# A change to a kernel

A Trainium2 kernel in raw Bass. Each change is traced through the code before it is run; then its result is given, and at the end why.

## The inputs

From the reference program:

~~~python
D_MODEL = 1024
BATCH = 1
SEQ = 256
DEPTH = 1
D_MIX = D_MODEL
ATTN_WIDTH = D_MIX // 2
HGRN_WIDTH = D_MIX - ATTN_WIDTH
ATTN_HEAD_DIM = 64
N_Q_HEADS = ATTN_WIDTH // ATTN_HEAD_DIM
N_KV_HEADS = 2
KV_WIDTH = N_KV_HEADS * ATTN_HEAD_DIM
WINDOW = 128
ATTN_BLOCK = 128
HGRN_HEAD_DIM = 128
N_HGRN_HEADS = HGRN_WIDTH // HGRN_HEAD_DIM
HGRN_CHUNK = 64
N_EXPERTS = 32
TOP_K = 4
D_EXPERT = D_MODEL
SWIGLU_LIMIT = 7.0
SWIGLU_ALPHA = 1.702
LN_EPS = 1e-5
RMS_EPS = 1e-6
DEEPNORM_ALPHA = (2.0 * DEPTH) ** 0.25
DEEPNORM_BETA = (8.0 * DEPTH) ** -0.25
IN_WIDTHS = (ATTN_WIDTH, KV_WIDTH, KV_WIDTH, HGRN_WIDTH, HGRN_WIDTH, HGRN_WIDTH, HGRN_WIDTH, HGRN_WIDTH)
IN_COLS = sum(IN_WIDTHS)
IN_SPLITS = tuple(int(c) for c in np.cumsum(IN_WIDTHS)[:-1])
kernel_name = 'hymba_swa_hgrn2_moe_encoder'
_drawn_inputs = setup_inputs
def setup_inputs(seed: int = 0) -> dict:
    key = jax.random.key(seed)
    ks = jax.random.split(key, 20)
    f32 = jnp.float32
    nrm = lambda k, shape, sc: jax.random.normal(k, shape, f32) * sc
    col_scale = jnp.concatenate([
        jnp.full((w,), sc, f32) for w, sc in zip(
            IN_WIDTHS, (1.0, 1.0, DEEPNORM_BETA, 1.0, DEEPNORM_BETA, 1.0, 1.0, 1.0))])
    return {
        'x': nrm(ks[0], (BATCH, SEQ, D_MODEL), 1.0),
        'emb_ln_g': 1.0 + nrm(ks[1], (D_MODEL,), 0.02),
        'emb_ln_b': nrm(ks[2], (D_MODEL,), 0.02),
        'w_in': nrm(ks[3], (DEPTH, D_MODEL, IN_COLS), D_MODEL ** -0.5) * col_scale,
        'attn_sink': nrm(ks[4], (DEPTH, N_Q_HEADS), 0.5),
        'hgrn_lb_logits': nrm(ks[5], (2, DEPTH + 1, HGRN_WIDTH), 0.1),
        'hgrn_norm_g': 1.0 + nrm(ks[6], (DEPTH, HGRN_WIDTH), 0.02),
        'w_out': nrm(ks[7], (DEPTH, D_MIX, D_MODEL), D_MIX ** -0.5 * DEEPNORM_BETA),
        'ln1_g': 1.0 + nrm(ks[8], (DEPTH, D_MODEL), 0.02),
        'ln1_b': nrm(ks[9], (DEPTH, D_MODEL), 0.02),
        'w_router': nrm(ks[10], (DEPTH, D_MODEL, N_EXPERTS), D_MODEL ** -0.5),
        'b_router': nrm(ks[11], (DEPTH, N_EXPERTS), 0.01),
        'w_up': nrm(ks[12], (DEPTH, N_EXPERTS, D_MODEL, 2 * D_EXPERT), D_MODEL ** -0.5),
        'b_up': nrm(ks[13], (DEPTH, N_EXPERTS, 2 * D_EXPERT), 0.01),
        'w_down': nrm(ks[14], (DEPTH, N_EXPERTS, D_EXPERT, D_MODEL), D_EXPERT ** -0.5 * DEEPNORM_BETA),
        'b_down': nrm(ks[15], (DEPTH, N_EXPERTS, D_MODEL), 0.01),
        'ln2_g': 1.0 + nrm(ks[16], (DEPTH, D_MODEL), 0.02),
        'ln2_b': nrm(ks[17], (DEPTH, D_MODEL), 0.02),
    }
def setup_inputs(seed=0):
    import zlib
    import numpy as np
    out = dict(_drawn_inputs(seed))
    spreads = {}
    factors = {'attn_sink': 4.59,
     'hgrn_norm_g': 4.64,
     'b_router': 2.935,
     'b_up': 8.0,
     'b_down': 8.0,
     'ln2_g': 2.864,
     'ln2_b': 2.874}
    for name, (base, spread) in spreads.items():
        noise = np.random.default_rng([zlib.crc32(name.encode()), seed]).standard_normal(out[name].shape)
        drawn = base * np.exp(spread * noise) if base else spread * noise
        out[name] = __import__('jax').numpy.asarray(drawn.astype(out[name].dtype))
    for name, factor in factors.items():
        out[name] = (out[name] * factor).astype(out[name].dtype)
    return out
~~~

## The kernel

This version passes the check below. Parts that the changes do not touch are left out, as marked.

~~~python
from contextlib import ExitStack
import concourse.bass as bass
# ... lines 3 to 8 stand in the diff
ACT = mybir.ActivationFunctionType
AX_X = mybir.AxisListType.X
P = 128
TOPK = 4
WINDOW = 128
HG_CHUNK = 64
# ... lines 15 to 19 left out
SLOTS = 64
def counted(eng, sem):
    state = {"n": 0}
    def tick(ins):
        state["n"] += 1
        ins.then_inc(sem, 1)
    def settle():
        eng.wait_ge(sem, state["n"])
    def link(ins):
        tick(ins)
        settle()
    return link, tick, settle, state
def encoder_layer(nc, x, emb_ln_g, emb_ln_b, w_in, attn_sink, hgrn_lb_logits, hgrn_norm_g, w_out,
                  ln1_g, ln1_b, w_router, b_router, w_up, b_up, w_down, b_down, ln2_g, ln2_b, out):
    D = x.shape[2]
    KT = D // P
    TT = x.shape[1] // P
    TOK = TT * P
    NE = w_router.shape[2]
    FF = w_down.shape[2]
# ... lines 40 to 44 left out
    NC = TOK // HG_CHUNK
    NPASS = NE + TOK * TOPK // (SLOTS + 1) + 1
    NPASS += NPASS % 2
    UPC, DNC = KT, KT // 2
    CHUNKS = UPC + DNC
    CW = 2 * FF
# ... lines 51 to 54 left out
    UNITS = [(n, h) for n, _, w in GROUPS for h in range(w // 256)]
    UI = {u: i for i, u in enumerate(UNITS)}
    WBUF = 3
    with ExitStack() as ctx:
        def sb(name, shape, dt=F32):
            return ctx.enter_context(nc.sbuf_tensor(name, shape, dt))
        def sem(name):
            return ctx.enter_context(nc.semaphore(name))
        bank = [ctx.enter_context(nc.psum_tensor(f"bank{i}", [P, 512], F32)) for i in range(8)]
        with nc.sbuf_tensor("ring_r", [P, CHUNKS, CW], F32R) as ring_r, \
                nc.sbuf_tensor("wbuf_r", [P, WBUF, 4096], F32R) as wbuf_r, \
                nc.sbuf_tensor("hT_r", [P, KT, TOK], F32R) as hT_r:
            pass
        ring = sb("ring", [P, CHUNKS, CW])
        wbuf = sb("wbuf", [P, WBUF, 4096])
        hT = sb("hT", [P, KT, TOK])
# ... lines 71 to 76 left out
        score = [wide(0), wide(1)]
        probT = [wide(2), wide(3)]
        state = ring[:, 2, :].rearrange("p (d i n) -> p d i n", d=2, i=2)
        state3 = ring[:, 3, 0:1024].rearrange("p (d n) -> p d n", d=2)
# ... lines 81 to 90 stand in the diff
        route = hT[:, :, :].rearrange("p k n -> p (k n)")
        hot = route[:, 0:2 * TT * TOPK * NE].rearrange("p (m t j e) -> p m t j e", m=2, t=TT, j=TOPK)
        pick = route[:, 512:512 + TT * SLOTS].rearrange("p (t n) -> p t n", t=TT)
        gpick = route[:, 640:640 + TT * 2 * SLOTS].rearrange("p (t n) -> p t n", t=TT)
        keyp, gatep = (route[:, o:o + TT * NPASS].rearrange("p (t n) -> p t n", t=TT) for o in (1024, 1152))
        keyT = route[0:NE, 1280:1280 + TOK]
        dlt = route[0:NE, 1536:1536 + 3 * NPASS].rearrange("p (i n) -> p i n", i=3)
        h_high = ring_r[:, 2, :].rearrange("p (k n) -> p k n", k=KT)
# ... lines 99 to 101 left out
        def w_raw(u):
            return wbuf[:, u % WBUF, 0:2048]
        lnp = sb("lnp", [P, 2, D])
        kpad = lnp[:, 0, :].rearrange("p (g o n) -> p g o n", g=NG, o=2)
        catm = sb("cat", [P, TT * D])
        cat = catm[:, :].rearrange("p (t n) -> p t n", t=TT)
        mixa = sb("mixa", [P, 4 * NH * TOK])
# ... lines 109 to 112 left out
        side = [mixa[:, 0:CW], wbuf[:, 1, 0:CW], wbuf[:, 1, CW:2 * CW], mixa[:, CW:2 * CW], catm[:, :]]
        SIDE = CHUNKS - len(side)
        va = sb("va", [P, TT, P])
        ident = sb("ident", [P, P])
# ... lines 117 to 120 left out
        dist = sb("dist", [P, TT, TOK])
        iota_s = sb("iota_s", [P, 2, SLOTS])
# ... lines 123 to 126 left out
        wr = sb("wr", [P, KT, NE])
# ... lines 128 to 130 left out
        embT = sb("embT", [P, 2, KT])
# ... lines 132 to 152 left out
        gate = sb("gate", [P, TT, NE])
        key = sb("key", [P, TT, NE])
        cnt = sb("cnt", [NE, 8])
        esel = sb("esel", [P, NPASS])
# ... lines 157 to 166 stand in the diff
                 "kpT_ready aT_ready S_ready chunk_used picked put_ps gath_done xg_ready xT_ps actT_ps "
                 "scat_done scat_read put_ready xT_ready actT_ready y_ready glu_ready sig_ready act_ready "
                 "acc_ready stored dve_step act_step pool_step tail_step").split()
# ... lines 170 to 173 left out
        chunk_in = [sem(f"chunk_in{i}") for i in range(CHUNKS)]
# ... lines 175 to 193 left out
        def job_is_done(eng, j):
            eng.wait_ge(s["job_done"], J[j] + 1)
# ... lines 196 to 205 left out
        def unit_is_done(eng, name, half=1):
            eng.wait_ge(s["proj_done"], UI[name, half if (name, 1) in UI else 0] + 1)
# ... lines 208 to 216 left out
            return proj_bank(name, c)[:, :].rearrange("p (h n) -> p h n", h=2)
        def chunk_of(d, i):
            return i if d == 0 else NC - 1 - i
# ... lines 220 to 226 stand in the diff
        def load_chunk(sp, e, c, aside=False):
            dst = side[c - SIDE] if aside else ring[:, c, :]
# ... lines 229 to 237 stand in the diff
            for t in range(TT):
                sp.dma_start(X[:, t, :], x_v[:, t, :]).then_inc(s[f"x_in{t}"], 16)
            for u, (name, h) in enumerate(UNITS):
                if u >= WBUF:
                    sp.wait_ge(s["proj_done"], u - WBUF + 1)
# ... lines 243 to 246 left out
                sp.dma_start(w_raw(u).rearrange("p (k n) -> p k n", k=KT),
                             w_in_v[:, :, c0:c0 + 256]).then_inc(win_in[u % WBUF], 16)
            for i in range(2):
                sp.wait_ge(s["proj_done"], len(UNITS) - 2 + i)
                sp.dma_start(wbuf[:, 1 + i, :].rearrange("p (k n) -> p k n", k=4),
                             w_out_v[:, 4 * i:4 * i + 4, :]).then_inc(s["wout_in"], 16)
# ... lines 253 to 262 left out
            sp.wait_ge(s["job_done"], J["o", 1, 0] + 1)
# ... lines 264 to 266 left out
            sp.wait_ge(s["rec_cat"], TT)
            load_chunk(sp, 0, 3)
            load_chunk(sp, 0, SIDE + 3, aside=True)
# ... lines 270 to 277 stand in the diff
            sp.wait_ge(s["x1_ready"], 2 * TT)
            sp.dma_start(lnp[:, 0, :], ln2_g[0].partition_broadcast(P)).then_inc(s["ln2_in"], 16)
            sp.dma_start(lnp[:, 1, :], ln2_b[0].partition_broadcast(P)).then_inc(s["ln2_in"], 16)
            def replaces(p, c):
                sp.wait_ge(s["chunk_used"], p * CHUNKS + c + 1)
# ... lines 283 to 285 left out
            for c in range(SIDE, CHUNKS):
# ... lines 287 to 291 left out
            for c in range(SIDE, CHUNKS):
# ... lines 293 to 298 left out
            npass = sp.value_load(plan[0:1, NPASS:NPASS + 1], min_val=NE, max_val=NPASS - 1)
            with sp.Fori(4, npass) as p:
                e = sp.value_load(plan[0:1, bass.ds(p, 1)], min_val=0, max_val=NE - 1)
                for c in range(CHUNKS):
                    replaces(p - 1, c)
                    load_chunk(sp, e, c)
            for t in range(TT):
                for n in range(2):
                    w = slice(n * D // 2, (n + 1) * D // 2)
# ... lines 308 to 311 left out
        def _(pool):
            link, _, _, _ = counted(pool, s["pool_step"])
            const, _, _, _ = counted(pool, s["consts"])
# ... lines 315 to 317 left out
            link(g.memset(ident[:, :], 0.0))
            const(g.affine_select(out=ident[:, :], in_=ident[:, :], compare_op=ALU.not_equal, fill=1.0, base=0,
# ... lines 320 to 331 left out
            link(g.iota(dist[:, :, :], pattern=[[-P, TT], [1, TOK]], base=0, channel_multiplier=-1,
                        allow_small_or_imprecise_dtypes=True))
            link(g.affine_select(out=dist[:, :, :], in_=dist[:, :, :], compare_op=ALU.is_ge, fill=FAR,
                                 base=WINDOW, pattern=[[P, TT], [-1, TOK]], channel_multiplier=1))
            const(g.affine_select(out=dist[:, :, :], in_=dist[:, :, :], compare_op=ALU.is_ge, fill=-FAR,
                            base=WINDOW, pattern=[[-P, TT], [1, TOK]],
                            channel_multiplier=-1))
            const(g.iota(iota_s[:, :, :], pattern=[[0, 2], [1, SLOTS]], base=0, channel_multiplier=0,
# ... lines 340 to 342 left out
            const(g.memset(esel[:, :], 0.0))
            const(g.memset(putT[:, :], 0.0))
            low, _, _, _ = counted(pool, s["low_ready"])
            padded, _, _, _ = counted(pool, s["pad_ready"])
            for u in range(len(UNITS)):
                high_is_ready(pool, u)
                low(g.tensor_tensor(w_part(u, 0), w_raw(u), w_part(u, 1).bitcast(F32), ALU.subtract))
            for d in range(2):
                job_is_done(pool, ("kpT", d, TT - 1))
                for o in range(2):
                    padded(g.memset(kpt(d, o)[(1 - o) * HG_CHUNK:(2 - o) * HG_CHUNK, :, :], 0.0))
            zero, _, _, _ = counted(pool, s["zeroed"])
# ... lines 355 to 360 stand in the diff
            a = nc.scalar
            link, tick, settle, _ = counted(act, s["act_step"])
            act.dma_start(rows[0:16, :], hgrn_lb_logits.rearrange("d i (h p) -> (d i h) p", p=P)).then_inc(s["rows_in"], 16)
            act.dma_start(rows[16:24, :], emb_ln_g.rearrange("(k p) -> k p", p=P)).then_inc(s["rows_in"], 16)
            act.dma_start(rows[24:32, :], emb_ln_b.rearrange("(k p) -> k p", p=P)).then_inc(s["rows_in"], 16)
            def ln_std(n, t):
                act.wait_ge(s["var_ready"], 2 * n + t + 1)
                a.activation(rstd[:, t:t + 1], mv[:, t, 1:2], ACT.Sqrt, bias=epsc[:, 0:1]).then_inc(s["std_ready"], 1)
            def preload(f):
                link(a.activation(warm[:, :], epsc[:, 0:1], f))
            def turned(kind, t, i):
                job_is_done(act, (kind, t, i))
                read(a.copy(hT[:, 4 * i:4 * i + 4, t * P:(t + 1) * P],
                            job_bank((kind, t, i))[:, :].rearrange("p (k n) -> p k n", k=4)), (kind, t, i))
            act.wait_ge(s["consts"], EPS_CONSTS)
# ... lines 376 to 378 left out
            def high(u):
                act.wait_ge(win_in[u % WBUF], 16 * (u // WBUF + 1))
                a.copy(w_part(u, 1), w_raw(u)).then_inc(s["high_act"], 1)
            high(0)
            act.wait_ge(s["hT_params"], 1)
            for t in range(TT):
                job_is_done(act, ("hT", t, 0))
                for k in range(4):
                    ins = a.activation(hT[:, k, t * P:(t + 1) * P], job_bank(("hT", t, 0))[:, k * P:(k + 1) * P],
                                       ACT.Identity, bias=embT[:, 1, k:k + 1], scale=embT[:, 0, k:k + 1])
                    tick(ins)
                settle()
                read(a.copy(h_high[:, 0:4, t * P:(t + 1) * P], hT[:, 0:4, t * P:(t + 1) * P]), ("hT", t, 0))
# ... lines 392 to 404 left out
            def log_gate(d):
                act.wait_ge(s["logf_ready"], d + 1)
                a.activation(hg[d]["C"], hg[d]["qe"], ACT.Ln).then_inc(s["logf_in"], 1)
            def exps(d):
                act.wait_ge(s["exps_in"], 2 * d + 1)
                a.activation(hg[d]["qrel"], hg[d]["A"], ACT.Exp).then_inc(s["k_ready"], 1)
                a.activation(hg[d]["krel"], hg[d]["A"], ACT.Exp, scale=-1.0).then_inc(s["k_ready"], 1)
                act.wait_ge(s["exps_in"], 2 * d + 2)
                a.activation(hg[d]["kp"], hg[d]["Dl"], ACT.Exp).then_inc(s["k_ready"], 1)
                a.activation(hg[d]["qe"], hg[d]["C"], ACT.Exp).then_inc(s["k_ready"], 1)
            def probs(b):
                act.wait_ge(s["mx_ready"], b + 1)
                for j in range(QPG):
                    sc = score[b % 2][:, j * TOK:(j + 1) * TOK]
                    tick(a.activation(sc, sc, ACT.Exp, bias=nm[:, b % 2, j:j + 1], scale=DH ** -0.5,
# ... lines 420 to 445 left out
            a.copy(tiles_of(q4, 1), pair("qa", 1)).then_inc(proj_read[GI["qa"]], 1)
# ... lines 447 to 470 left out
            def cat_turned(i):
                job_is_done(act, ("catT", i, 0))
                read(a.copy(hT[:, 2 * i:2 * i + 2, :].rearrange("p k n -> p (k n)"), job_bank(("catT", i, 0))[:, :]),
# ... lines 474 to 477 left out
            for t in range(TT):
                job_is_done(act, ("o", t, 0))
                for h in range(NH):
                    w = slice(h * P, (h + 1) * P)
# ... lines 482 to 485 left out
                a.activation(rr[:, t, :], ssq[:, t, :], ACT.Sqrt, bias=epsc[:, 1:2], scale=1.0 / P).then_inc(s["rms_std"], 1)
                if t == 0:
                    job_is_done(act, ("catT", 2, 0))
                    read(a.copy(hT[:, 4:8, 0:P], job_bank(("catT", 2, 0))[:, :].rearrange("p (k n) -> p k n", k=4)),
# ... lines 490 to 497 left out
            for t in range(TT):
                a.activation(g4[:, t, :], m8[:, t, 0:TOPK], ACT.Exp, bias=nm0[:, t:t + 1],
                             accum_out=gs[:, t:t + 1]).then_inc(s["g4_ready"], 1)
            def tokens_in(p):
                act.wait_ge(s["gath_done"], p + 1)
                a.copy(xg, bank[0][:, :]).then_inc(s["xg_ready"], 1)
                act.wait_ge(s["xT_ps"], p + 1)
                a.copy(xT.rearrange("p (c i) s -> p i c s", c=2),
                       bank[1][:, :].rearrange("p (i c s) -> p i c s", i=4, c=2)).then_inc(s["xT_ready"], 1)
            def expert_pass(p, last=False):
                for n in range(2):
                    act.wait_ge(s["glu_ready"], 2 * p + n + 1)
                    w = slice(n * 256, n * 256 + 256)
                    a.activation(sig[:, w], glu[:, w], ACT.Sigmoid, scale=SIG_ALPHA).then_inc(s["sig_ready"], 1)
                if last:
                    preload(ACT.Sqrt)
                act.wait_ge(s["put_ps"], p + 2)
                a.copy(putT[:, :], bank[2][:, 0:TOK]).then_inc(s["put_ready"], 1)
                act.wait_ge(s["actT_ps"], p + 1)
                a.copy(actT, bank[3][:, :]).then_inc(s["actT_ready"], 1)
# ... lines 518 to 531 stand in the diff
                expert_pass(p)
            expert_pass(last_pass, last=True)
            for t in range(TT):
                ln_std(2, t)
        @block.vector
        def _(dve):
            v = nc.vector
            link, tick, settle, vstate = counted(dve, s["dve_step"])
            def norm_stats(src, t):
                for h in range(2):
                    tick(v.bn_stats(st[:, t, h, :], src[:, t, h * 512:(h + 1) * 512]))
# ... lines 543 to 548 left out
            for t in range(TT):
# ... lines 550 to 553 left out
                v.tensor_scalar(X[:, t, :], X[:, t, :], mv[:, t, 0:1], rstd[:, t:t + 1], ALU.subtract,
                                ALU.mult).then_inc(s["h_ready"], 1)
            dve.wait_ge(s["lb_ps"], 1)
# ... lines 557 to 559 left out
            for t in range(TT):
                job_is_done(dve, ("hT", t, 1))
                for k in range(4):
                    tick(v.tensor_scalar(hT[:, 4 + k, t * P:(t + 1) * P], job_bank(("hT", t, 1))[:, k * P:(k + 1) * P],
                                         embT[:, 0, 4 + k:5 + k], embT[:, 1, 4 + k:5 + k], ALU.mult, ALU.add))
                settle()
                tt = slice(t * P, (t + 1) * P)
                read(v.tensor_copy(h_high[:, 4:8, tt], hT[:, 4:8, tt]), ("hT", t, 1))
            for t in range(TT):
                tt = slice(t * P, (t + 1) * P)
                for i in range(2):
                    k4 = slice(4 * i, 4 * i + 4)
                    job_is_read(dve, ("hT", t, i))
                    v.tensor_tensor(h_low[:, k4, tt], hT[:, k4, tt], h_high[:, k4, tt].bitcast(F32),
                                    ALU.subtract).then_inc(s["h_split"], 1)
            link(v.tensor_tensor(lbs[:, :, :], lbt[:, :, 0, :], lbt[:, :, 1, :], ALU.max))
# ... lines 576 to 581 stand in the diff
            link(v.tensor_tensor(lbs[:, :, :], lbe[:, :, 0, :], lbe[:, :, 1, :], ALU.add))
            link(v.reciprocal(lbs[:, :, :], lbs[:, :, :]))
            link(v.tensor_tensor(lb[:, :, :], lbe[:, :, 0, :], lbs[:, :, :], ALU.mult))
            link(v.tensor_scalar(oml[:, :, :], lb[:, :, :], -1.0, 1.0, ALU.mult, ALU.add))
            job_is_done(dve, ("hT", 1, 1))
            dve.wait_ge(s["emb_in"], 32)
            for t in range(TT):
                link(v.tensor_tensor(X[:, t, :], X[:, t, :], lnp[:, 0, :], ALU.mult))
                link(v.tensor_tensor(X[:, t, :], X[:, t, :], lnp[:, 1, :], ALU.add))
            link(v.memset(kpad, 0.0))
            unit_is_done(dve, "kv")
            for g in range(NG):
                for o in range(2):
                    tick(v.tensor_copy(kpad[o * DH:(o + 1) * DH, g, o, :], proj_bank("kv", 0)[g * DH:(g + 1) * DH, 0:TOK]))
            tick(v.tensor_copy(va[:, :, :], proj_bank("kv", 1)[:, 0:TOK].rearrange("p (t n) -> p t n", t=TT)))
            settle()
            dve.sem_inc(proj_read[GI["kv"]], 1)
            def cseq(ap):
                return ap.rearrange("p (c n) -> p c n", n=HG_CHUNK)
            def gates(d):
                dve.wait_ge(proj_read[GI[f"zf{d}"]], 1)
                B = hg[d]
                for h in range(NH):
                    w = slice(h * TOK, (h + 1) * TOK)
                    tick(v.tensor_scalar(B["qe"][:, w], B["k"][:, w], oml[:, d, h:h + 1], lb[:, d, h:h + 1], ALU.mult, ALU.add))
                settle()
                v.tensor_scalar(B["k"], B["qe"], -1.0, 1.0, ALU.mult, ALU.add).then_inc(s["logf_ready"], 1)
            def rescaled(d):
                B = hg[d]
                dve.wait_ge(s["logf_in"], d + 1)
                way = slice(None, None, -1) if d else slice(None)
                link(v.tensor_tensor_scan(B["C"][:, way], scanm, B["C"][:, way], 0.0, ALU.mult, ALU.add))
                last, ref = (HG_CHUNK - 1, HG_CHUNK // 2) if d == 0 else (0, HG_CHUNK - 1 - HG_CHUNK // 2)
                C3 = cseq(B["C"])
                shape = [P, NH * NC, HG_CHUNK]
                v.tensor_tensor(cseq(B["A"]), C3, C3[:, :, ref:ref + 1].broadcast_to(shape),
                                ALU.subtract).then_inc(s["exps_in"], 1)
                v.tensor_tensor(cseq(B["Dl"]), C3[:, :, last:last + 1].broadcast_to(shape), C3,
                                ALU.subtract).then_inc(s["exps_in"], 1)
            def q_in():
# ... lines 622 to 626 left out
                dve.sem_inc(proj_read[GI["qh"]], 1)
            def scaled(d):
                B = hg[d]
                dve.wait_ge(s["k_ready"], 4 * d + 4)
                last = HG_CHUNK - 1 if d == 0 else 0
                tick(v.tensor_copy(decay[:, d, :], cseq(B["qe"])[:, :, last]))
# ... lines 633 to 662 left out
            def mixed(b):
# ... lines 664 to 673 left out
                dve.sem_inc(s["attn_cat"], 1)
                dve.sem_inc(job_read[J["pv", b, 0] % 4], 1)
# ... lines 676 to 727 left out
            dve.sem_inc(proj_read[GI["zg"]], 1)
# ... lines 729 to 731 left out
            for t in range(TT):
# ... lines 733 to 740 left out
                dve.sem_inc(s["rec_cat"], 1)
                dve.sem_inc(job_read[J["o", t, 0] % 4], 1)
# ... lines 743 to 745 left out
            def logits(t):
                dve.wait_ge(s["logit_done"], t + 1)
                link(v.tensor_tensor(lg[:, t, :], bank[4 + t][:, 0:NE], br[:, :], ALU.add))
# ... lines 749 to 752 left out
            for t in range(TT):
                for n in range(2):
                    dve.wait_ge(s["mix_done"], 2 * t + n + 1)
                    w = slice(n * 512, n * 512 + 512)
                    tick(v.scalar_tensor_tensor(out=X[:, t, w], in0=X[:, t, w], scalar=DEEP_ALPHA,
                                                in1=bank[4 + 2 * t + n][:, :], op0=ALU.mult, op1=ALU.add))
# ... lines 759 to 762 left out
                for n in range(2):
                    w = slice(n * 512, n * 512 + 512)
                    tick(v.scalar_tensor_tensor(out=X[:, t, w], in0=X[:, t, w], scalar=mv[:, t, 0:1],
                                                in1=lnp[:, 0, w], op0=ALU.subtract, op1=ALU.mult))
# ... lines 767 to 770 left out
                    v.scalar_tensor_tensor(out=X[:, t, w], in0=X[:, t, w], scalar=rstd[:, t:t + 1],
                                           in1=lnp[:, 1, w], op0=ALU.mult, op1=ALU.add).then_inc(s["x1_ready"], 1)
# ... lines 773 to 775 left out
            dve.sem_inc(s["top_ready"], 1)
            four = [P, TT, TOPK, NE]
            for t in range(TT):
                tick(v.tensor_tensor(hot[:, 0, t, :, :], iota_s[:, 0:1, 0:NE].broadcast_to([P, TOPK, NE]),
                                     i8f[:, t, 0:TOPK].unsqueeze(2).broadcast_to([P, TOPK, NE]), ALU.is_equal))
            settle()
            v.tensor_reduce(mask[:, :, :], hot[:, 0, :, :, :].rearrange("p t j e -> p t e j"), AX_X,
                            ALU.add).then_inc(s["mask_ready"], 1)
            dve.wait_ge(s["mask_ready"], 1)
            dve.wait_ge(s["rank_done"], 1)
            link(v.scalar_tensor_tensor(out=key[:, :, :], in0=bank[6][:, 0:TT * NE].rearrange("p (t e) -> p t e", t=TT),
                                        scalar=NOT_HERE, in1=mask[:, :, :], op0=ALU.add, op1=ALU.mult))
            v.tensor_scalar(key[:, :, :], key[:, :, :], -NOT_HERE, None, ALU.add).then_inc(s["key_ready"], 1)
# ... lines 789 to 795 stand in the diff
            for t in range(TT):
                tick(v.tensor_tensor(hot[:, 1, t, :, :], hot[:, 0, t, :, :],
                                     g4[:, t, :].unsqueeze(2).broadcast_to([P, TOPK, NE]), ALU.mult))
            settle()
            v.tensor_reduce(gate[:, :, :], hot[:, 1, :, :, :].rearrange("p t j e -> p t e j"), AX_X,
                            ALU.add).then_inc(s["gate_ready"], 1)
            link(v.tensor_copy(cnt[:, 0:1], bank[7][0:NE, 0:1]))
            for i in range(1, TOK // SLOTS):
                tick(v.tensor_scalar(cnt[:, i:i + 1], cnt[:, 0:1], float(SLOTS * i + 1), None, ALU.is_ge))
            settle()
# ... lines 806 to 812 stand in the diff
            link(v.scalar_tensor_tensor(out=dlt[:, 2, :], in0=dlt[:, 0, :], scalar=cnt[:, 4:5], in1=dlt[:, 1, :],
# ... lines 814 to 821 stand in the diff
                tick(v.tensor_scalar(acc[:, t, :], X[:, t, :], DEEP_ALPHA, None, ALU.mult))
            dve.wait_ge(s["plan_ps"], 1)
            v.tensor_copy(plan[0:1, 0:NPASS], bank[4][0:1, 0:NPASS]).then_inc(s["plan_ready"], 1)
            v.tensor_scalar(plan[0:1, NPASS:NPASS + 1], bank[4][0:1, NPASS:NPASS + 1], float(NE), None,
                            ALU.add).then_inc(s["plan_ready"], 1)
            v.tensor_scalar(plan[0:1, NPASS + 1:NPASS + 2], bank[4][0:1, NPASS:NPASS + 1], float(NE - 1), None,
                            ALU.add).then_inc(s["plan_ready"], 1)
            tick(v.tensor_copy(keyp[:, :, :], bank[6][:, 128:128 + TT * NPASS].rearrange("p (t n) -> p t n", t=TT)))
            tick(v.tensor_copy(gatep[:, :, :], bank[6][:, 256:256 + TT * NPASS].rearrange("p (t n) -> p t n", t=TT)))
            settle()
            dve.sem_inc(s["scat_read"], 1)
            done = vstate["n"]
            def scattered(p, q):
                dve.wait_ge(s["scat_done"], 4 * p + q + 1)
                w = slice((q % 2) * 512, (q % 2) * 512 + 512)
                v.tensor_tensor(acc[:, q // 2, w], acc[:, q // 2, w], bank[4 + q][:, :], ALU.add).then_inc(s["scat_read"], 1)
            def expert_pass(p, here, following, last=False):
                dve.wait_ge(s["put_ps"], p + 1)
                for t in range(TT):
                    v.tensor_scalar(gpick[:, t, :], iota_s[:, :, :].rearrange("p a n -> p (a n)"),
                                    keyp[:, t, here], gatep[:, t, here],
                                    ALU.is_equal, ALU.mult).then_inc(s["picked"], 1)
                dve.wait_ge(s["gath_done"], p + 1)
                dve.wait_ge(s["chunk_used"], p * CHUNKS + 2)
                for t in range(0 if last else TT):
                    v.tensor_scalar(pick[:, t, :], iota_s[:, 0, :], keyp[:, t, following], None,
                                    ALU.is_equal).then_inc(s["picked"], 1)
                if not last:
                    v.tensor_copy(bsel[:, :], esel[:, following].broadcast_to([P, SLOTS])).then_inc(s["picked"], 1)
                for n in range(2):
                    dve.wait_ge(s["chunk_used"], p * CHUNKS + UPC)
                    pair = bank[n][:, :].rearrange("p (f two) -> p f two", two=2)
                    w = slice(n * 256, n * 256 + 256)
                    v.tensor_scalar(glu[:, w], pair[:, :, 0], LIMIT, None, ALU.min).then_inc(s["glu_ready"], 1)
                    v.tensor_scalar(lin[:, w], pair[:, :, 1], LIMIT, -LIMIT, ALU.min, ALU.max).then_inc(s["dve_step"], 1)
                for n in range(2):
                    w = slice(n * 256, n * 256 + 256)
                    dve.wait_ge(s["dve_step"], done + 4 * p + 2 + n)
                    dve.wait_ge(s["glu_ready"], 2 * p + n + 1)
                    v.scalar_tensor_tensor(out=lin[:, w], in0=lin[:, w], scalar=1.0, in1=glu[:, w],
                                           op0=ALU.add, op1=ALU.mult).then_inc(s["dve_step"], 1)
                    dve.wait_ge(s["dve_step"], done + 4 * p + 3 + n)
                    dve.wait_ge(s["sig_ready"], 2 * p + n + 1)
# ... lines 865 to 871 stand in the diff
                    scattered(p, q)
            dve.wait_ge(s["plan_ready"], 3)
            npass = dve.value_load(plan[0:1, NPASS:NPASS + 1], min_val=NE, max_val=NPASS - 1)
            expert_pass(0, slice(0, 1), slice(1, 2))
            last_pass = dve.value_load(plan[0:1, NPASS + 1:NPASS + 2], min_val=NE - 1, max_val=NPASS - 2)
            with dve.Fori(1, last_pass) as p:
                expert_pass(p, bass.ds(p, 1), bass.ds(p + 1, 1))
            expert_pass(last_pass, bass.ds(last_pass, 1), None, last=True)
            _, t3, s3, _ = counted(dve, s["tail_step"])
            dve.wait_ge(s["ln2_in"], 32)
            for t in range(TT):
                for n in range(2):
                    dve.wait_ge(s["scat_done"], 4 * npass + 2 * t + n + 1)
# ... lines 885 to 887 left out
            for t in range(TT):
                dve.wait_ge(s["var_ready"], 2 * TT + t + 1)
                for n in range(2):
                    w = slice(n * 512, n * 512 + 512)
                    t3(v.scalar_tensor_tensor(out=acc[:, t, w], in0=bank[4 + 2 * t + n][:, :], scalar=mv[:, t, 0:1],
                                              in1=lnp[:, 0, w], op0=ALU.subtract, op1=ALU.mult))
# ... lines 894 to 896 left out
                for n in range(2):
                    w = slice(n * 512, n * 512 + 512)
                    v.scalar_tensor_tensor(out=acc[:, t, w], in0=acc[:, t, w], scalar=rstd[:, t:t + 1],
                                           in1=lnp[:, 1, w], op0=ALU.mult, op1=ALU.add).then_inc(s["acc_ready"], 1)
        @block.tensor
        def _(pe):
            mm = nc.tensor.matmul
            tr = nc.tensor.transpose
            pe.wait_ge(s["consts"], IDENT_CONSTS)
            def turn(b, src, tiles):
                for n, (t, k) in enumerate(tiles):
                    ins = tr(b[:, n * P:(n + 1) * P], src[:, t, k * P:(k + 1) * P], ident[:, :])
                return ins
            def keep_warm(b, n):
                for _ in range(n):
                    mm(b[:, 0:P], ident[:, :], ident[:, :], start=True, stop=True)
            WARM = {("hT", 0, 0): 14, ("x1T", 1, 0): 3, ("x1T", 1, 1): 4}
            def project(name, half):
# ... lines 915 to 919 left out
                w_low, w_high = (w_part(u, i).rearrange("p (k n) -> p k n", k=KT) for i in range(2))
                def products(outs, columns=True):
                    for i, (wp, hp) in enumerate(((w_high, h_high), (w_high, h_low), (w_low, h_high))):
# ... lines 923 to 928 left out
                        for k in range(KT):
                            for out, wc, hc in outs:
                                ops = (wp[:, k, wc], hp[:, k, hc])
                                ins = mm(out, *(ops if columns else ops[::-1]), start=(i == 0 and k == 0),
                                         stop=(i == 2 and k == KT - 1))
                    return ins
                tiles = [slice(i * P, (i + 1) * P) for i in range(2)]
                side_by = slice(half * 256, half * 256 + 256)
                if name in ("zf0", "zf1", "qh", "qa"):
                    ins = products([(proj_bank(name, c)[:, side_by], tiles[c], slice(0, TOK)) for c in range(2)])
# ... lines 939 to 945 left out
                ins.then_inc(s["proj_done"], 1)
            def mix_out(t, part_, n):
                if part_ == 0 and n == 0:
                    pe.wait_ge(proj_read[GI["zg" if t == 0 else "ih"]], 1)
                    pe.wait_ge(s["wout_in"], 32)
# ... lines 951 to 978 left out
            for step in STEPS:
# ... lines 980 to 1003 left out
                if step == ("hT", 1, 0):
                    pe.wait_ge(s["rows_in"], 48)
                    tr(bank[7][:, 0:32], rows[:, :], ident[0:32, 0:32]).then_inc(s["lb_ps"], 1)
                if kind == "hT":
                    pe.wait_ge(s["h_ready"], d + 1)
# ... lines 1009 to 1028 left out
                elif kind == "pT":
                    pe.wait_ge(s["prob_ready"], d + 1)
                    for q in range(2):
                        for kt in range(TT):
                            src = score[d % 2][:, (2 * i + q) * TOK + kt * P:(2 * i + q) * TOK + (kt + 1) * P]
                            ins = tr(b[:, q * TOK + kt * P:q * TOK + (kt + 1) * P], src, ident[:, :])
                elif kind == "pv":
# ... lines 1036 to 1038 left out
                    for q in range(QPG):
                        for kt in range(TT):
                            ins = mm(b[:, q * DH:(q + 1) * DH],
                                     probT[d % 2][:, q * TOK + kt * P:q * TOK + (kt + 1) * P],
                                     va[:, kt, g * DH:(g + 1) * DH], start=(kt == 0), stop=(kt == TT - 1))
                elif kind == "kpT":
                    pe.wait_ge(s["kpT_ready"], d + 1)
                    for h in range(NH):
                        ins = tr(b[:, h * P:(h + 1) * P], hg[d]["kp"][:, h * TOK + i * P:h * TOK + (i + 1) * P], ident[:, :])
                elif kind == "aT":
                    pe.wait_ge(s["aT_ready"], 2 * d + 2)
                    for h in range(NH):
                        w = slice(h * TOK + i * P, h * TOK + (i + 1) * P)
                        ins = mm(b[:, h * P:(h + 1) * P], hg[d]["krel"][:, w], hg[d]["qrel"][:, w], start=True, stop=True)
                elif kind == "kv":
# ... lines 1054 to 1057 left out
                    for h in range(NH):
                        w = slice(h * P, (h + 1) * P)
                        ins = mm(b[:, w], kpt(d, c % 2)[:, c // 2, w], ih[:, c // 2, w], start=True, stop=True)
                elif kind == "o":
                    ins = recur(b, d)
                ins.then_inc(s["job_done"], 1)
            keep_warm(bank[6], 7)
            pe.wait_ge(s["mask_ready"], 1)
            pe.wait_ge(s["consts"], CONSTS)
            mm(bank[6][:, 0:NE], below[:, :], mask[:, 0, :], start=True, stop=True)
            mm(bank[6][:, NE:2 * NE], ones[:, :], mask[:, 0, :], start=True, stop=False)
            mm(bank[6][:, NE:2 * NE], below[:, :], mask[:, 1, :], start=False, stop=True)
            for t in range(TT):
                ins = mm(bank[7][0:NE, 0:1], mask[:, t, :], ones[:, 0:1], start=(t == 0), stop=(t == TT - 1))
            ins.then_inc(s["rank_done"], 1)
            def places():
                pe.wait_ge(s["gate_ready"], 1)
                pe.wait_ge(s["ex_ready"], 1)
                for t in range(TT):
                    tr(bank[5][0:NE, t * P:(t + 1) * P], key[:, t, :], ident[:, :])
                    tr(bank[5][0:NE, TOK + t * P:TOK + (t + 1) * P], gate[:, t, :], ident[:, :])
                mm(bank[7][0:NE, 1:2], below[0:NE, 0:NE], cnt[:, 4:5], start=True, stop=True).then_inc(s["route_done"], 1)
            def passes():
                pe.wait_ge(s["sel_ready"], 1)
                for t in range(TT):
                    w = slice(t * P, (t + 1) * P)
                    o = slice(128 + t * NPASS, 128 + (t + 1) * NPASS)
                    mm(bank[6][:, o], keyT[:, w], esel[0:NE, :], start=True, stop=False)
                    mm(bank[6][:, o], ones[0:NE, :], base[:, :], start=False, stop=True)
                    mm(bank[6][:, 256 + t * NPASS:256 + (t + 1) * NPASS], putT[0:NE, w], esel[0:NE, :], start=True, stop=True)
                mm(bank[4][0:1, 0:NPASS], part[0:NE, 0:1], esel[0:NE, :], start=True, stop=True)
                mm(bank[4][0:1, NPASS:NPASS + 1], cnt[:, 4:5], ones[0:NE, 0:1], start=True, stop=True).then_inc(s["plan_ps"], 1)
            def gather():
                for t in range(TT):
                    for c in range(2):
                        ins = mm(bank[0][c * SLOTS:(c + 1) * SLOTS, :], pick[:, t, :], X[:, t, c * 512:(c + 1) * 512],
                                 start=(t == 0), stop=(t == TT - 1))
                ins.then_inc(s["gath_done"], 1)
            def gather_turned(p):
                pe.wait_ge(s["xg_ready"], p + 1)
                for i in range(4):
                    ins = tr(bank[1][:, i * P:(i + 1) * P], xg[:, i * P:(i + 1) * P], ident[:, :])
# ... lines 1100 to 1106 stand in the diff
                if c >= SIDE and isinstance(p, int) and p in (0, 2):
                    pe.wait_ge(side_in[c - SIDE], 16 if p == 0 else 32)
                    return side[c - SIDE]
                pe.wait_ge(chunk_in[c], 16 * p + 16 if c < SIDE or not isinstance(p, int) else 16)
                return ring[:, c, :]
            def hidden(p, last):
                pe.wait_ge(s["xT_ready"], p + 1)
                for k in range(KT):
                    wk = weights(p, k)
                    for n in range(2):
                        for c in range(2):
                            ins = mm(bank[n][c * SLOTS:(c + 1) * SLOTS, :], xT[:, k, :],
                                     wk[:, c * FF + n * 512:c * FF + (n + 1) * 512], start=(k == 0), stop=(k == KT - 1))
                    ins.then_inc(s["chunk_used"], 1)
# ... lines 1121 to 1127 stand in the diff
                                   bup[:, c * FF + n * 512:c * FF + (n + 1) * 512], start=False, stop=False)
                    if isinstance(p, int) and (p, k) == (0, 4):
                        passes()
                    if last and k == 3:
                        pe.wait_ge(s["scat_read"], 4 * p + 1)
# ... lines 1133 to 1146 stand in the diff
                for t in range(TT):
                    ins = tr(bank[2][:, t * P:(t + 1) * P], gpick[:, t, :], ident[:, :])
                ins.then_inc(s["put_ps"], 1)
                if last:
# ... lines 1151 to 1157 stand in the diff
                    gather()
                else:
                    keep_warm(bank[0], 4)
                pe.wait_ge(s["actT_ready"], p + 1)
# ... lines 1162 to 1172 stand in the diff
            for t in range(TT):
                for hh in range(2):
                    job_is_read(pe, ("x1T", t, hh))
            keep_warm(bank[0], 4)
            pe.wait_ge(s["picked"], TT + 1)
            gather()
            pe.sem_inc(s["put_ps"], 1)
# ... lines 1180 to 1184 left out
            for c in range(SIDE, CHUNKS):
                pe.sem_inc(chunk_in[c], 32)
            npass = pe.value_load(plan[0:1, NPASS:NPASS + 1], min_val=NE, max_val=NPASS - 1)
            last_pass = pe.value_load(plan[0:1, NPASS + 1:NPASS + 2], min_val=NE - 1, max_val=NPASS - 2)
# ... lines 1189 to 1195 stand in the diff
        'w_router', 'b_router', 'w_up', 'b_up', 'w_down', 'b_down', 'ln2_g', 'ln2_b']
_OUTS = [((1, 256, 1024), 'float32')]
def kernel(**inputs):
# ... lines 1199 to 1215 left out
~~~

## The check

Each version is built for the chip and then run in the instruction-level simulator with its race detector on. The run must end, and the outputs must be finite and agree with the reference within bounds. A version can fail by a data race, a semaphore race, a deadlock, NaN or inf, wrong values, a read of memory that it has not written, or a refusal by the build. The simulator fills memory that was never written with NaN and refuses most reads of bytes that still belong to an earlier tile. The race detector takes semaphore waits and drains, with what follows from them, as order. Queue order serves between TensorE's matmuls and transposes, except in the row-tile case below; on another engine it does not order a compute instruction's write after an earlier compute instruction's read, whatever the distance. It also counts as data races, when nothing orders them, two engines on one PSUM bank and 32-partition quadrant, reads included; two matmuls from different row tiles of one tiling mode into one bank and quadrant; and two Pool instructions in which different Q7 cores both read or both write the same 16 partitions, the cores being counted from each operand's start partition. A wait on an engine's compute instruction covers its earlier compute instructions. Most reads of SBUF or PSUM bytes last written under another tensor's name are refused, padding included.

## Change 1, to the kernel above

~~~diff
--- before.py
+++ after.py
@@ -3,6 +3,7 @@
 from concourse import mybir
 F32 = mybir.dt.float32
 F32R = mybir.dt.float32r
+BF16 = mybir.dt.bfloat16
 I32 = mybir.dt.int32
 U32 = mybir.dt.uint32
 ALU = mybir.AluOpType
@@ -81,10 +82,11 @@
         scanm = wide(7)
         def S(d, i):
             return state[:, d, i, :] if i < 2 else state3[:, d, :]
-        bup = wbuf[:, 0, 0:2 * FF]
-        ysb = wbuf[:, 0, 2048:3072]
-        xT = wbuf[:, 0, 3072:3584].rearrange("p (k s) -> p k s", k=KT)
-        actT = wbuf[:, 0, 3584:4096]
+        ysb = wbuf[:, 0, 1024:1536]
+        xT = wbuf[:, 0, 1536:2048].rearrange("p (k s) -> p k s", k=KT)
+        actT = wbuf[:, 0, 2048:2560]
+        braw = wbuf[0:3 * NE, 0, 2048:4096]
+        bup = wbuf[:, 0, 0:1024].bitcast(BF16)
         acc = wbuf[:, 2, 0:TT * D].rearrange("p (t n) -> p t n", t=TT)
         glu, lin, sig, act_ = (wbuf[:, 2, TT * D + i * 512:TT * D + (i + 1) * 512] for i in range(4))
         X = sb("X", [P, TT, D])
@@ -157,10 +159,11 @@
         base = sb("base", [NE, NPASS])
         plan = sb("plan", [1, NPASS + 2], I32)
         xg = dist[:, :, :].rearrange("p t n -> p (t n)")
-        bsel = sb("bsel", [P, SLOTS])
+        bsel = sb("bsel", [P, SLOTS], BF16)
+        trio = sb("trio", [P, NE])
         putT = sb("putT", [P, TOK])
         names = ("x_in0 x_in1 emb_in rows_in high_act high_dve low_ready h_split ln1_in ln2_in par_in "
-                 "wout_in bias_in zeroed consts h_ready lb_ps proj_done job_done logf_ready logf_in exps_in "
+                 "wout_in bias_in bup_in bup_ready zeroed consts h_ready lb_ps proj_done job_done logf_ready logf_in exps_in "
                  "k_ready var_ready std_ready zg_sig mx_ready prob_ready attn_cat rec_cat rms_std mix_half "
                  "pad_ready mix_done hT_params x1_ready logit_done top_ready g4_ready mask_ready gate_ready "
                  "rank_done ex_ready route_done key_ready sel_ready plan_ps plan_ready lbm_ready lb_exp "
@@ -220,7 +223,7 @@
         w_in_v = w_in[0].rearrange("(k p) n -> p k n", p=P)
         w_out_v = w_out[0].rearrange("(k p) n -> p k n", p=P)
         up_v = w_up[0].rearrange("e (k p) n -> e k p n", p=P)
-        dn_v = w_down[0].rearrange("e (a i p) n -> e i p a n", a=2, p=P)
+        dn_v = w_down[0].rearrange("e (i p a) n -> e i p (a n)", p=P, a=2)
         x_v = x[0].rearrange("(t p) n -> p t n", p=P)
         out_v = out[0].rearrange("(t p) n -> p t n", p=P)
         block = ctx.enter_context(nc.Block())
@@ -229,9 +232,7 @@
             if c < UPC:
                 src = up_v[e, c] if isinstance(e, int) else up_v[bass.ds(e, 1), c].rearrange("a p n -> (a p) n")
             else:
-                dst = dst.rearrange("p (a n) -> p a n", a=2)
-                src = dn_v[e, c - UPC] if isinstance(e, int) else \
-                    dn_v[bass.ds(e, 1), c - UPC].rearrange("o p a n -> (o p) a n")
+                src = dn_v[e, c - UPC] if isinstance(e, int) else dn_v[bass.ds(e, 1), c - UPC].rearrange("o p n -> (o p) n")
             sp.dma_start(dst, src).then_inc(side_in[c - SIDE] if aside else chunk_in[c], 16)
         @block.sync
         def _(sp):
@@ -270,8 +271,10 @@
             sp.wait_ge(s["job_done"], J["catT", 3, 0] + 1)
             load_chunk(sp, 0, SIDE + 4, aside=True)
             sp.wait_ge(s["zeroed"], 2)
-            sp.dma_start(bup[0:NE, :], b_up[0]).then_inc(s["bias_in"], 16)
-            sp.dma_start(ysb[0:NE, :], b_down[0]).then_inc(s["bias_in"], 16)
+            for i in range(3):
+                sp.dma_start(braw[i * NE:(i + 1) * NE, :], b_up[0]).then_inc(s["bup_in"], 16)
+            for c in range(2):
+                sp.dma_start(ysb[c * SLOTS:c * SLOTS + NE, :], b_down[0][:, c * 512:(c + 1) * 512]).then_inc(s["bias_in"], 16)
             for c in range(SIDE, CHUNKS):
                 if c not in EARLY:
                     load_chunk(sp, 1, c)
@@ -355,6 +358,15 @@
             pool.wait_ge(s["proj_done"], len(UNITS))
             zero(g.memset(bup, 0.0))
             zero(g.memset(ysb, 0.0))
+            pool.wait_ge(s["bup_in"], 48)
+            bias, _, _, _ = counted(pool, s["bup_ready"])
+            second, third = slice(NE, 2 * NE), slice(2 * NE, 3 * NE)
+            bias(g.tensor_copy(bup[0:3 * NE, :], braw))
+            bias(g.tensor_tensor(braw, braw, bup[0:3 * NE, :], ALU.subtract))
+            bias(g.tensor_copy(bup[second, :], braw[second, :]))
+            bias(g.tensor_copy(bup[third, :], braw[third, :]))
+            bias(g.tensor_tensor(braw[third, :], braw[third, :], bup[third, :], ALU.subtract))
+            bias(g.tensor_copy(bup[third, :], braw[third, :]))
         CONSTS, EPS_CONSTS, IDENT_CONSTS = 12, 2, 3
         @block.scalar
         def _(act):
@@ -518,14 +530,14 @@
                 if not last:
                     tokens_in(p + 1)
                 act.wait_ge(s["chunk_used"], (p + 1) * CHUNKS)
-                for n in range(1 if last else 2):
-                    a.copy(ysb[:, n * 512:(n + 1) * 512], bank[2 + n][:, :]).then_inc(s["y_ready"], 1)
+                w = slice(0, 256 if last else 512)
+                a.copy(ysb[:, w], bank[2][:, w]).then_inc(s["y_ready"], 1)
             tokens_in(0)
             preload(ACT.Sigmoid)
             act.wait_ge(s["plan_ready"], 3)
             act.wait_ge(s["bias_in"], 32)
             act.sem_inc(s["put_ready"], 1)
-            act.sem_inc(s["y_ready"], 2)
+            act.sem_inc(s["y_ready"], 1)
             last_pass = act.value_load(plan[0:1, NPASS + 1:NPASS + 2], min_val=NE - 1, max_val=NPASS - 2)
             expert_pass(0)
             with act.Fori(1, last_pass) as p:
@@ -576,6 +588,8 @@
             v.tensor_tensor(lbe[:, :, :, :], lbt[:, :, :, :],
                             lbs[:, :, :].unsqueeze(2).broadcast_to([P, 2, 2, NH]), ALU.subtract).then_inc(s["lbm_ready"], 1)
             dve.wait_ge(s["consts"], CONSTS)
+            link(v.tensor_tensor(trio[:, :], ident[:, 0:NE], ident[:, NE:2 * NE], ALU.add))
+            link(v.tensor_tensor(trio[:, :], trio[:, :], ident[:, 2 * NE:3 * NE], ALU.add))
             link(v.scalar_tensor_tensor(out=dist[:, :, :], in0=dist[:, :, :], scalar=-1.0, in1=dist[:, :, :],
                                         op0=ALU.mult, op1=ALU.min))
             dve.wait_ge(s["lb_exp"], 1)
@@ -789,7 +803,7 @@
             dve.wait_ge(s["key_ready"], 1)
             for t in range(TT):
                 v.tensor_scalar(pick[:, t, :], iota_s[:, 0, :], key[:, t, 0:1], None, ALU.is_equal).then_inc(s["picked"], 1)
-            v.tensor_copy(bsel[:, :], ident[:, 0:1].broadcast_to([P, SLOTS])).then_inc(s["picked"], 1)
+            v.tensor_copy(bsel[:, :], trio[:, 0:1].broadcast_to([P, SLOTS])).then_inc(s["picked"], 1)
             dve.wait_ge(s["g4_ready"], TT)
             link(v.reciprocal(gs[:, :], gs[:, :]))
             link(v.tensor_tensor(g4[:, :, :], g4[:, :, :], gs[:, :].unsqueeze(2).broadcast_to([P, TT, TOPK]), ALU.mult))
@@ -806,7 +820,8 @@
             v.tensor_reduce(cnt[:, 4:5], cnt[:, 1:4], AX_X, ALU.add).then_inc(s["ex_ready"], 1)
             dve.wait_ge(s["route_done"], 1)
             tick(v.tensor_copy(keyT, bank[5][0:NE, 0:TOK]))
-            tick(v.tensor_copy(putT[0:NE, :], bank[5][0:NE, TOK:2 * TOK]))
+            for c in range(2):
+                tick(v.tensor_copy(putT[c * SLOTS:c * SLOTS + NE, :], bank[5][0:NE, TOK:2 * TOK]))
             link(v.tensor_scalar(cnt[:, 5:6], bank[7][0:NE, 1:2], float(NE), None, ALU.add))
             link(v.tensor_scalar(dlt[:, 0, :], iota_s[0:NE, 0, 0:NPASS], cnt[:, 5:6], None, ALU.subtract))
             link(v.tensor_scalar(dlt[:, 1, :], dlt[:, 0, :], 0.0, None, ALU.is_ge))
@@ -814,8 +829,9 @@
                                         op0=ALU.is_lt, op1=ALU.mult))
             link(v.tensor_scalar(dlt[:, 0, :], dlt[:, 0, :], 1.0, -float(SLOTS), ALU.add, ALU.mult))
             tick(v.tensor_tensor(base[:, :], dlt[:, 0, :], dlt[:, 2, :], ALU.mult))
-            tick(v.tensor_copy(esel[0:NE, NE:NPASS], dlt[:, 2, NE:NPASS]))
-            tick(v.tensor_copy(esel[0:NE, 0:NE], ident[0:NE, 0:NE]))
+            for i in range(3):
+                tick(v.tensor_copy(esel[i * NE:(i + 1) * NE, NE:NPASS], dlt[:, 2, NE:NPASS]))
+            tick(v.tensor_copy(esel[:, 0:NE], trio[:, :]))
             settle()
             dve.sem_inc(s["sel_ready"], 1)
             for t in range(TT):
@@ -865,7 +881,7 @@
                     v.tensor_tensor(act_[:, w], lin[:, w], sig[:, w], ALU.mult).then_inc(s["act_ready"], 1)
                 if last:
                     dve.wait_ge(s["chunk_used"], (p + 1) * CHUNKS)
-                    v.tensor_copy(ysb[:, 512:1024], bank[3][:, :]).then_inc(s["y_ready"], 1)
+                    v.tensor_copy(ysb[:, 256:512], bank[2][:, 256:512]).then_inc(s["y_ready"], 1)
                     return
                 dve.wait_ge(s["scat_read"], 4 * p + 1)
                 for q in range(4):
@@ -1100,7 +1116,8 @@
                 ins.then_inc(s["xT_ps"], 1)
             def scatter(start=True, stop=True):
                 for q in range(4):
-                    mm(bank[4 + q][:, :], putT[:, (q // 2) * P:(q // 2 + 1) * P], ysb[:, (q % 2) * 512:(q % 2 + 1) * 512],
+                    r = slice((q % 2) * SLOTS, (q % 2 + 1) * SLOTS)
+                    mm(bank[4 + q][:, :], putT[r, (q // 2) * P:(q // 2 + 1) * P], ysb[r, :],
                        start=start, stop=stop).then_inc(s["scat_done"], 1)
             NPICK = 2 * TT + 1
             def weights(p, c):
@@ -1121,7 +1138,7 @@
                     if k == 0:
                         if isinstance(p, int) and p == 0:
                             places()
-                            pe.wait_ge(s["bias_in"], 32)
+                            pe.wait_ge(s["bup_ready"], 6)
                         for n in range(2):
                             for c in range(2):
                                 mm(bank[n][c * SLOTS:(c + 1) * SLOTS, :], bsel[:, :],
@@ -1133,14 +1150,14 @@
                         for q in range(4):
                             mm(bank[4 + q][:, :], ident[:, :], acc[:, q // 2, (q % 2) * 512:(q % 2 + 1) * 512],
                                start=True, stop=False)
-                        pe.wait_ge(s["y_ready"], 2 * p + 2)
+                        pe.wait_ge(s["y_ready"], p + 1)
                         pe.wait_ge(s["put_ready"], p + 1)
                         scatter(start=False, stop=False)
             def expert_pass(p, last=False):
                 hidden(p, last)
                 if not last:
                     pe.wait_ge(s["scat_read"], 4 * p + 1)
-                    pe.wait_ge(s["y_ready"], 2 * p + 2)
+                    pe.wait_ge(s["y_ready"], p + 1)
                     pe.wait_ge(s["put_ready"], p + 1)
                     scatter()
                 pe.wait_ge(s["picked"], NPICK * p + TT + 1 + TT)
@@ -1151,7 +1168,7 @@
                     keep_warm(bank[3], 12)
                 pe.wait_ge(s["act_ready"], 2 * p + 2)
                 for i in range(4):
-                    ins = tr(bank[3][:, i * P:(i + 1) * P], act_[:, i * P:(i + 1) * P], ident[:, :])
+                    ins = tr(bank[3][:, i * P:(i + 1) * P], act_[:, (i // 2) * 256 + i % 2:(i // 2 + 1) * 256:2], ident[:, :])
                 ins.then_inc(s["actT_ps"], 1)
                 if not last:
                     pe.wait_ge(s["picked"], NPICK * p + 2 * TT + 2 + TT)
@@ -1162,11 +1179,12 @@
                 pe.wait_ge(s["put_ready"], p + 2)
                 for i in range(DNC):
                     wk = weights(p, UPC + i)
-                    for n in range(2):
+                    for a in range(2):
+                        at = (i % 2 * 2 + a) * P + i // 2 * SLOTS
                         for c in range(2):
-                            ins = mm(bank[2 + n][c * SLOTS:(c + 1) * SLOTS, :], actT[:, i * P + c * SLOTS:i * P + (c + 1) * SLOTS],
-                                     wk[:, c * D + n * 512:c * D + (n + 1) * 512],
-                                     start=(i == 0), stop=(i == DNC - 1))
+                            ins = mm(bank[2][c * SLOTS:(c + 1) * SLOTS, :], actT[:, at:at + SLOTS],
+                                     wk[:, a * D + c * 512:a * D + (c + 1) * 512],
+                                     start=(i == 0 and a == 0), stop=(i == DNC - 1 and a == 1))
                     ins.then_inc(s["chunk_used"], 1)
                     if i == 1 and not last:
                         gather_turned(p + 1)
@@ -1189,7 +1207,7 @@
             with pe.Fori(3, last_pass) as p:
                 expert_pass(p)
             expert_pass(last_pass, last=True)
-            pe.wait_ge(s["y_ready"], 2 * npass + 2)
+            pe.wait_ge(s["y_ready"], npass + 2)
             pe.wait_ge(s["put_ready"], npass + 1)
             scatter(start=False)
 _INS = ['x', 'emb_ln_g', 'emb_ln_b', 'w_in', 'attn_sink', 'hgrn_lb_logits', 'hgrn_norm_g', 'w_out', 'ln1_g', 'ln1_b',
~~~

### Trace

1. The diff, hunk by hunk.
- `BF16` is added.
- Views of `wbuf[:, 0, :]` in fp32 columns: `bup` 0:1024 as bf16 [128, 2048], `ysb` 1024:1536, `xT` 1536:2048, `actT` 2048:2560, `braw` 2048:4096 on partitions 0:96.
- `bsel` becomes bf16; new `trio`, `bup_in`, `bup_ready`.
- `dn_v` becomes `(i p a)`; `load_chunk` loads it flat.
- SP loads `b_up` three times into `braw`, and `b_down` halves into `ysb` partitions 0:32 and 64:96.
- Pool splits `braw` into three bf16 parts in `bup`.
- ACT copies bank 2 into `ysb`, with one `y_ready` per pass.
- DVE builds `trio`, fills `bsel`, `putT` and `esel` from it, and copies the last `ysb` half from bank 2.
- PE: `scatter` uses 64-partition slices `r`; the bias wait is `bup_ready` 6; the `y_ready` waits change; `act_` is read with stride 2; the down matmuls go into bank 2 only.

2. Layout. The ranges are disjoint except `actT` inside `braw`, on partitions 0:96. Is `braw` finished before `actT` is written? ACT writes `actT` after `actT_ps >= 1`. PE raises that in pass 0 after `pe.wait_ge(s["bup_ready"], 6)`, which covers all six Pool instructions, so the chain orders the overlap. The `braw` DMA follows `sp.wait_ge(s["zeroed"], 2)`, and Pool's memsets follow `proj_done >= len(UNITS)`, so the earlier users of `wbuf` slot 0 are finished. All views carry the name `wbuf`.

3. Pool split. `counted` returns `link` first, so each `bias(...)` increments and then waits. The sequence is serial and ends at 6.
- `bup_in` takes 3 × 16 = 48 and is waited on only at 48.
- After the subtraction `braw` holds the residual. Partitions 32:64 take its bf16 rounding; partitions 64:96 take the residual of that. The three rows sum to `b_up` almost exactly.
- Input pairs start on the same partition (0 and 0, 64 and 64).
- Partitions 96:128 of `bup` keep the memset zero.

4. `trio` and `esel`. `trio[p, j]` is 1 where p = j, 32+j or 64+j, and rows 96:128 are zero.
- It is written after `dve.wait_ge(s["consts"], CONSTS)`, and both adds are linked.
- `esel[0:NE, 0:NE]` is still the identity, which `passes()` needs.
- The extra columns are copied to partitions 0, 32 and 64; rows 96:128 stay zero from Pool.
- The bias matmul now has bf16 `bsel` and bf16 `bup`, and accumulates with `start=False` after the k = 0 matmul has set the bits. Its operand dtypes match.
- The extra `link` calls come before `done = vstate["n"]`, so that count follows them.

5. Down projection indices. Row f of `w_down` is i·256 + 2p + a.
- `act_` partition c·64+s, column n·256+j holds hidden unit c·512 + n·256 + j.
- Transpose i' reads columns (i'//2)·256 + i'%2 + 2p. So `actT[p, i'·128 + c·64 + s]` is unit c·512 + (i'//2)·256 + 2p + i'%2.
- For chunk i and a, `at` selects i' = (i%2)·2 + a and c = i//2. The unit is (i//2)·512 + (i%2)·256 + 2p + a = i·256 + 2p + a. For i = 3, a = 1, `at` = 448 and the slice ends at 512.
- Output half c lands on bank 2 partitions c·64 onward. The two groups use different quadrants, and each starts once. The values agree.

6. Bank 2 reuse. The down matmuls follow `put_ready >= p + 2`, so ACT has copied the `putT` transposes out. The next pass's transposes into bank 2 follow `scatter`, which follows `y_ready >= p + 1` for that pass, meaning the previous pass's copy out of bank 2 is done. In the last pass the wait sits in `hidden` at k = 3. Both directions are ordered.

7. `y_ready` counts. The seed gives 1, and pass p raises it to p + 2.
- Pass 0 waits for 1, pass 1 for 2, a middle pass 10 for 11.
- The last pass, p = npass − 1, waits for npass in `hidden`.
- ACT and DVE then add one each, giving npass + 2, which matches the final wait. No wait is placed on npass + 1, the value either engine could supply. No deadlock or ambiguous wait appears.

8. First scatter data. `ysb` rows 0:32 and 64:96 hold the `b_down` halves (`bias_in` = 32, waited on by ACT before the seed), and the other rows are zero. `putT` holds the gates on the same rows and zero elsewhere. Later `putT` has two copies of the slots, since `gpick` uses `iota_s` with pattern `[[0, 2], [1, SLOTS]]`. The sums are right.

9. Do the scatter matmuls conflict across row tiles? They now have K = 64. q = 0 and 2 use rows 0:64, q = 1 and 3 use rows 64:128.
- Within one call the banks are 4, 5, 6 and 7, all different.
- Across calls, bank 4+q always receives row tile q%2, so no bank sees two row tiles of this mode.
- Earlier writers of those banks (`places`, `passes`, the `ident` seeding) start at row 0, with K = 32 or 128, which are other tiling modes.
- Consecutive calls are also separated by `scat_read >= 4p + 1`. The last two calls use the same tile per bank.

The listed row-tile race is not met here.

10. Last pass, bank 2. ACT runs `act.wait_ge(s["chunk_used"], (p + 1) * CHUNKS)` and then `a.copy(ysb[:, w], bank[2][:, w])` with w = 0:256. DVE runs `dve.wait_ge(s["chunk_used"], (p + 1) * CHUNKS)` and then `v.tensor_copy(ysb[:, 256:512], bank[2][:, 256:512])`.
- With CHUNKS = 12 and npass = 32, both waits are for 384, released by the same PE increment.
- Both instructions read all 128 partitions, so all four quadrants of bank 2.

Does anything order them?
- DVE's earlier waits in this pass (`put_ps`, `gath_done`, `chunk_used`, `glu_ready`, `sig_ready`) are met before ACT's copy issues, and DVE has no wait on `y_ready`.
- ACT's earlier waits (`glu_ready`, `put_ps`, `actT_ps`) likewise precede DVE's copy.
- The next link from DVE to ACT, `var_ready` in `ln_std`, comes after ACT's copy in ACT's queue.

The removed lines kept the pair apart: ACT read bank 2 and DVE read `bank[3]`. The Trainium skill, "PSUM — Partial Sum Buffer", states that a ScalarE read and a VectorE read on one bank and quadrant collide even at disjoint columns. The check counts two engines on one bank and quadrant as a data race, reads included. The pair is unordered on every schedule.

11. Build. `bsel` shrinks by 128 bytes per partition and `trio` adds 128, so no space sum is needed. The stride-2 SBUF input of the transposes is a free-dimension step, and the fp32 PSUM outputs remain contiguous. The DVE copies to partitions 32 and 64 have one input each. No printed line shows an illegal operand.

12. Weighing. Indices, counts and the `braw`/`actT` overlap close on printed lines. The one fault found is the unordered ACT and DVE read of bank 2 in the last expert pass, which every run reaches, and nothing found earlier stops the run before it. The forecast is a PSUM bank conflict reported as a data race.

Verdict before the run: it fails with a data race (chance of passing: 6 in 100).

### Result

The version failed with a data race.

~~~text
PsumBankConflict: PSUM bank conflict (core 0): Activation READ(bank2) and the earlier DVE READ(bank2) both use PSUM bank 2, partitions 0-31, and nothing orders them: the earlier instruction is DVE instruction #767 and engine Activation is only synchronized with DVE instructions through #766.
Prior Instruction I-1379 : DVE TensorCopy wait:S[chunk_used]>=R[DVE_tmp_1376] out=[dt.float32@wbuf_set+1280:[[12288, 128], [1, 256]]] in=[dt.float32@bank2_set+256:[[512, 128], [1, 256]]]  update:S[y_ready]++1
Current Instruction I-702 : ACT TensorCopy wait:S[chunk_used]>=R[Activation_tmp_699] out=[dt.float32@wbuf_set+1024:[[12288, 128], [1, 256]]] in=[dt.float32@bank2_set:[[512, 128], [1, 256]]]  update:S[y_ready]++1
~~~

## Trying a fix

Step 10 of the trace found this fault. DVE #767 is the copy from `bank2_set+256`, the ACT copy starts at `bank2_set`, both 128 partitions by 256 columns, and ACT knows DVE only through #766. Columns do not separate quadrants; partition halves do, keeping two engines and two `y_ready` increments.

~~~diff
--- before.py
+++ after.py
@@ -531,6 +531,6 @@
                     tokens_in(p + 1)
                 act.wait_ge(s["chunk_used"], (p + 1) * CHUNKS)
-                w = slice(0, 256 if last else 512)
-                a.copy(ysb[:, w], bank[2][:, w]).then_inc(s["y_ready"], 1)
+                r = slice(0, SLOTS if last else P)
+                a.copy(ysb[r, :], bank[2][r, :]).then_inc(s["y_ready"], 1)
             tokens_in(0)
             preload(ACT.Sigmoid)
@@ -882,5 +882,5 @@
                 if last:
                     dve.wait_ge(s["chunk_used"], (p + 1) * CHUNKS)
-                    v.tensor_copy(ysb[:, 256:512], bank[2][:, 256:512]).then_inc(s["y_ready"], 1)
+                    v.tensor_copy(ysb[SLOTS:P, :], bank[2][SLOTS:P, :]).then_inc(s["y_ready"], 1)
                     return
                 dve.wait_ge(s["scat_read"], 4 * p + 1)
~~~

ACT now reads bank 2 on partitions 0:64 and DVE on 64:128, so they share no quadrant. Together they still write all of `ysb`, and both increments remain, so the final wait for npass + 2 stands. Both copies follow `chunk_used`, hence the last earlier scatter and the previous `ysb` write. No space changes. The remaining risk is a fault that the conflict hid, in the final scatter or in the values; none is seen, so a pass is likely. Chance of passing: 87 in 100.

The patched version passed the check.

The run confirms that splitting bank 2 by partitions removes the conflict. The count still suits the final wait: if npass is 32, it is 1 + 31 + 2 = 34 = npass + 2. The patched version was not run on a chip. The patch cures the fault: ACT and DVE read different quadrants, and no wait is added. It gives up the split by columns, so each of the two copies now covers 512 columns instead of 256; both engines still empty the bank and can overlap. No other place needs mending.

## Why change 1 failed

The deciding rule is stated in the check and in the Trainium skill, "PSUM — Partial Sum Buffer": two engines may not use one bank and quadrant at once, reads and disjoint columns included. Before the change, DVE's read of `bank[3]` protected the split. A chip would be harmed where the copies overlap, since that page reports a collision error and wrong data for such readers; no chip run is shown.

The trace in hindsight. Step 10 decided it, and it holds. Step 1 is wrong on one point: the diff fills `putT` from `bank[5]` and the extra `esel` columns from `dlt`, not from `trio`; steps 4 and 8 have these right, and nothing rested on the slip. Step 7 recounts: 1 + (npass − 1) = npass before the last pass, plus two gives npass + 2, a count that the patched version keeps. Step 5 recounts: `at` = 3 × 128 + 64 = 448. Step 10 takes npass as 32, which no printed line shows; both copies wait for the same count, (p + 1) * CHUNKS, whatever npass is. Step 2's claim that earlier users of `wbuf` slot 0 are finished rested partly on left-out lines. The patched version keeps the `braw`/`actT` overlap, the stride-2 transposes, the bf16 bias matmul and the 64-row `scatter`, and the check accepts them; they were not run on a chip.

To carry over. When a change merges matmul outputs from two PSUM banks into one, list every engine that evacuates the bank, including special last-pass branches. ScalarE and VectorE reads of one bank and quadrant must be ordered, directly or through other engines, even at disjoint columns; reads split by whole quadrants need no order.
